# A change to a kernel

A Trainium2 kernel in raw Bass. Each change is traced through the code before it is run; then its result is given, and at the end why.

## The inputs

From the reference program:

~~~python
D_MODEL = 1024
BATCH = 1
SEQ = 256
DEPTH = 2
GRID_W = 64
CTX_LEN = 256
HEAD_DIM = 64
ATTN_WIDTH = D_MODEL // 2
N_Q_HEADS = ATTN_WIDTH // HEAD_DIM
N_KV_HEADS = N_Q_HEADS // 4
GQA_GROUP = N_Q_HEADS // N_KV_HEADS
KV_WIDTH = N_KV_HEADS * HEAD_DIM
POOL_WINDOWS = (2, 4, 8, 16)
N_POOL_GROUPS = len(POOL_WINDOWS)
POOL_WIDTH = D_MODEL // 4
POOL_GROUP = POOL_WIDTH // N_POOL_GROUPS
N_FOURIER_GROUPS = 4
FOURIER_WIDTH = D_MODEL // 4
FOURIER_GROUP = FOURIER_WIDTH // N_FOURIER_GROUPS
MIX_WIDTH = ATTN_WIDTH + POOL_WIDTH + FOURIER_WIDTH
Q_END = ATTN_WIDTH
K_END = Q_END + KV_WIDTH
KV_END = K_END + KV_WIDTH
POOL_END = KV_END + POOL_WIDTH
IN_WIDTH = POOL_END + FOURIER_WIDTH
D_FF = -(-8 * D_MODEL // (3 * 256)) * 256
Q_BLOCK = 128
ROPE_THETA = 10000.0
EPS = 1e-6
DEPTH_2 = 1
D_MIX = D_MODEL
D_ATT = D_MIX // 2
ATT_HEAD_DIM = 64
ATT_HEADS = D_ATT // ATT_HEAD_DIM
D_MLSTM = D_MIX - D_ATT
MLSTM_HEADS = 4
MLSTM_HEAD_DIM = D_MLSTM // MLSTM_HEADS
def setup_inputs(seed=0):
    out = dict(first_inputs(seed))
    for name, value in second_inputs(seed + 1).items():
        if name != "x":
            out[name + "_2"] = value
    return out
def setup_inputs(seed=0):
    import zlib
    import numpy as np
    out = dict(_drawn_inputs(seed))
    spreads = {}
    factors = {'b_ada': 2.732,
     'g_mix': 4.772,
     'g_ffn': 2.847,
     'q_gain': 8.0,
     'k_gain': 8.0,
     'pool_scale': 6.508,
     'b_ada_2': 3.596,
     'norm1_g_2': 8.0,
     'conv_b_2': 64.0,
     'attn_out_g_2': 8.0,
     'mlstm_out_g_2': 8.0,
     'norm2_g_2': 8.0,
     'b_rg_2': 8.0,
     'b_re_2': 34.337,
     'norm_f_g_2': 8.755}
    for name, (base, spread) in spreads.items():
        noise = np.random.default_rng([zlib.crc32(name.encode()), seed]).standard_normal(out[name].shape)
        drawn = base * np.exp(spread * noise) if base else spread * noise
        out[name] = jnp.asarray(drawn.astype(out[name].dtype))
    for name, factor in factors.items():
        out[name] = (out[name] * factor).astype(out[name].dtype)
    return out
~~~

## The kernel

This version passes the check below. Parts that the changes do not touch are left out, as marked.

~~~python
import numpy as np
import concourse.bass as bass
from concourse import mybir
F32 = mybir.dt.float32
F32R = mybir.dt.float32r
BF16 = mybir.dt.bfloat16
I32 = mybir.dt.int32
U32 = mybir.dt.uint32
ALU = mybir.AluOpType
ACT = mybir.ActivationFunctionType
AX = mybir.AxisListType
D = 1024
KT = 8
NEG = -1.0e30
EPS = 1e-6
HALF = 11
# ... lines 17 to 23 left out
V_N1, V_N2, V_NF, V_CW, V_CB, V_AG, V_MG = 56, 64, 72, 80, 112, 120, 124
# ... lines 25 to 27 left out
S_ID, S_BD, S_COS, S_SIN = 0, 128, 256, 512
S_END = 768
B_R2, B_TRI, B_TRIT, B_SLT, B_IOTA, B_FREQ, B_MOD, B_PICK, B_PMOD = 0, 128, 384, 512, 640, 896, 897, 1025, 1281
B_END = 1282
def constants():
# ... lines 33 to 78 left out
    res[:, S_COS:S_SIN] = np.cos(ang)
    res[:, S_SIN:S_END] = np.sin(ang)
# ... lines 81 to 86 stand in the diff
    two[:, B_IOTA:B_FREQ] = np.arange(256)
    two[:, B_PMOD] = i % CAP
# ... lines 89 to 95 left out
KB = 1024
BASE = 16512
SLOTS = 8
# ... lines 99 to 101 left out
        self.slot, self.landed, self.fill, self.used, self.after = slot, landed, fill, None, None
class Ring:
    def __init__(self, n):
        self.n, self.i, self.held, self.counts, self.inside, self.loads = n, 0, set(), [0] * n, [None] * n, []
    def plan(self, fill, hold=False, parts=1):
        while self.i % self.n in self.held:
            self.i += 1
        k = self.i % self.n
        self.i += 1
        if hold:
            self.held.add(k)
        self.counts[k] += 16 * parts
        load = Load(k, self.counts[k], fill)
        load.after, self.inside[k] = self.inside[k], load
        self.loads.append(load)
        return load
class Tile:
    def __init__(self, parts, n, N, pair=None):
        self.parts, self.n, self.N, self.out, self.pair, self.bank, self.after = parts, n, N, None, pair, None, None
def fm(ap, k):
    return ap.rearrange("p (k n) -> p k n", k=k)
def block_program(nc, A):
    def sem(name):
        return nc.alloc_semaphore(name)
    def at(name, shape, dt, off):
        return nc.alloc_sbuf_tensor_at(name, shape, dt, offset=BASE + off)
    oX, oH, oG, oR, oZ, oS, oW = 0, 16 * KB, 48 * KB, 92 * KB, 156 * KB, 176 * KB, 176 * KB + 9888
    o2 = oG + 16 * KB
    XT = at("XT", [128, KT, 512], F32, oX)
    HH = at("HH", [128, KT, 512], F32R, oH)
    HL = at("HL", [128, KT, 512], F32R, oH + 16 * KB)
    GH = at("GH", [128, HALF, 512], F32R, oG)
    GL = at("GL", [128, HALF, 512], F32R, oG + 22 * KB)
    R = [at(f"R{i}", [128, 2048], F32, oR + 8 * KB * i) for i in range(SLOTS)]
    WH = [at(f"WH{i}", [128, HALF, 128], F32R, oW + i * 11264) for i in range(2)]
    WL = [at(f"WL{i}", [128, HALF, 128], F32R, oW + i * 11264 + 5632) for i in range(2)]
    QT = at("QT", [128, 4, 512], F32, oZ)
    KTr = at("KTr", [128, 512], F32, oZ + 8 * KB)
    Z = at("Z", [128, 4, 640], F32, oZ + 10 * KB)
    TMP = [at(f"TMP{i}", [128, 512], F32, oZ + 2 * KB * i) for i in range(8)]
    RES = at("RES", [128, S_END], F32, oS)
    ONES = at("ONES", [128, 128], F32, oS + 3072)
    VEC = at("VEC", [128, 304], F32, oS + 3584)
# ... lines 145 to 147 left out
    ST = at("ST", [128, 48], F32, oS + 8640)
    EB = at("EB", [128, 8], F32, oS + 8832)
# ... lines 150 to 152 left out
    ZT = [at(f"ZT{i}", [128, 512], F32, oG + 2 * KB * i) for i in range(3)]
    HSQ = [at(f"HSQ{q}", [128, 512], F32, oG + 6 * KB + 2 * KB * q) for q in range(5)]
    RSQ = at("RSQ", [128, 512], F32, oG + 22 * KB)
    RSK = at("RSK", [32, 512], F32, oG + 24 * KB)
# ... lines 157 to 162 left out
    PT = [at(f"PT{i}", [128, 4, 256], F32, oH + 24 * KB + 4 * KB * i) for i in range(2)]
    M2H = at("M2H", [128, 8, 256], F32R, oG)
    M2L = at("M2L", [128, 8, 256], F32R, oG + 8 * KB)
    QKM = at("QKM", [128, 8, 259], F32, o2)
    QK2 = at("QK2", [128, 8, 256], F32, o2 + 8320)
# ... lines 168 to 174 stand in the diff
    POSI = at("POSI", [128, 256], I32, oZ + 11 * KB)
    QA = at("QA", [128, 4, 256], F32, oZ)
    KA = at("KA", [128, 4, 256], F32, oZ + 4 * KB)
    VA = at("VA", [128, 2, 512], F32, oZ + 8 * KB)
    VM = at("VM", [128, 2, 512], F32, oZ + 12 * KB)
    OM = at("OM", [128, 4, 256], F32, oZ + 16 * KB)
    ZU = [XT[:, 0, 256:512], at("ZU1", [128, 256], F32, oG + 2 * KB)[:, :]]
# ... lines 182 to 187 stand in the diff
    QW = at("QW", [128, 4, 128], F32, oZ + 8 * KB)
    KW = at("KW", [128, 4, 128], F32, oZ + 10 * KB)
    CN = at("CN", [128, 4, 129], F32, oG + 4 * KB)
    HN = at("HN", [128, 4, 2, 128], F32, oG + 12 * KB)
    DN = at("DN", [128, 4, 256], F32, o2)
    JK = XT[:, 0, 256:512]
    AO = [XT[:, 1 + p, 256:512] for p in range(4)]
# ... lines 195 to 209 left out
    SLOT = [at(f"SLOT{i}", [128, 2, 256], F32, oH + 16 * KB + 2 * KB * i) for i in range(2)]
    SB_T = [at(f"SBT{i}", [128, 256], F32, oH + 20 * KB + KB * i) for i in range(3)]
    U = [at(f"U{i}", [128, 256], F32, oH + 23 * KB + KB * i) for i in range(2)]
    SIL = at("SIL", [128, 4, 32], F32, oH + 25 * KB)
    HT = [at(f"HT{i}", [128, 4, 32], F32, oH + 26 * KB + 512 * i) for i in range(2)]
    Y = [at(f"Y{i}", [128, 256], F32, oH + 27 * KB + KB * i) for i in range(2)]
    ZERO = at("ZERO", [128, 512], BF16, oH + 30 * KB)
    SS = at("SS", [128, 2, 4], F32, oH + 29 * KB)
    RS = at("RS", [128, 2], F32, oH + 29 * KB + 64)
    JUNK = [at(f"JUNK{i}", [128, 256], F32, oH + 16 * KB + KB * i) for i in range(8)]
    OUT = at("OUT", [128, 2, 1024], F32, oR + 24 * KB)
    PS = [nc.alloc_psum_tensor(f"ps{i}", [128, 512], F32) for i in range(8)]
    ident = RES[:, S_ID:S_BD]
    bd = RES[:, S_BD:S_COS]
# ... lines 224 to 227 left out
    d_res, d_vec, d_wp, d_two, d_wr, d_out = (sem(n) for n in ("d_res", "d_vec", "d_wp", "d_two", "d_wr", "d_out"))
# ... lines 229 to 232 left out
    s_wh, s_wl, s_mm, s_xr = (sem(n) for n in ("s_wh", "s_wl", "s_mm", "s_xr"))
    s_evi, s_ztr, s_z = (sem(n) for n in ("s_evi", "s_ztr", "s_z"))
    s_hsq, s_hnm, s_hln, s_hex, s_hnd, s_rp, s_rope = (
        sem(n) for n in ("s_hsq", "s_hnm", "s_hln", "s_hex", "s_hnd", "s_rp", "s_rope"))
    s_sco, s_max, s_ex, s_rcp, s_nrm, s_tn, s_pt, s_pv = (
# ... lines 238 to 240 left out
    s_tab, s_cs, s_cv, s_cvs, s_gt, s_ao, s_m2h, s_m2l, s_mla, s_mld, s_mlp = (
# ... lines 242 to 244 left out
    s_mc, s_mn, s_num, s_hq, s_hr, s_hf, s_mt = (sem(n) for n in ("s_mc", "s_mn", "s_num", "s_hq", "s_hr", "s_hf", "s_mt"))
    s_cvt, s_warm, s_wd = sem("s_cvt"), sem("s_warm"), sem("s_wd")
    s_kq, s_hbc, s_hpk = sem("s_kq"), sem("s_hbc"), sem("s_hpk")
    s_ints, s_join, s_fsq, s_fr, s_fo = (sem(n) for n in ("s_ints", "s_join", "s_fsq", "s_fr", "s_fo"))
    ring = Ring(SLOTS)
# ... lines 250 to 269 left out
        return ring.plan(fill, parts=3)
    def const_load(name, n):
        return ring.plan(lambda e, k: e.dma_start(R[k][:, 0:n], A[name]).then_inc(d_ring[k], 16), hold=True)
    tiles, ada = [], []
# ... lines 274 to 282 left out
    def plan_tiles(src, cols, N, fill=0, each=8):
# ... lines 284 to 297 left out
        load = ring.plan(fill, parts=2)
        for x in range(2):
            tiles.append(Tile([(load, 128 * x, 8)], 128, N, pair=x))
        load.used = (s_wl, len(tiles))
    tok = [token_load("x"), token_load("ctx")]
    for load in tok:
        load.used = (s_xt, 8)
    plan_ada(8)
    consts, first_of = [], {}
    for i in range(2):
        N = 512 if i == 0 else 256
        first_of["in", i] = len(tiles)
        more = 2 if i == 0 else 0
# ... lines 311 to 322 left out
        for load in consts[i]:
# ... lines 324 to 330 left out
        ring.held = set()
        for half in range(2):
# ... lines 333 to 344 left out
            for c in range(4):
                pair = [(down_load(A["w_down"][i], HALF * half + k0, kn, 256 * c), kn) for k0, kn in ((0, 6), (6, 5))]
                for j in range(2):
                    tiles.append(Tile([(load, 128 * j, kn) for load, kn in pair], 128, N))
# ... lines 349 to 359 stand in the diff
        if name == "g":
            load = column_load(A["w_in_2"][0], 3584, 8)
# ... lines 362 to 367 left out
        load.used = (s_wl, len(tiles))
# ... lines 369 to 375 stand in the diff
        for j in range(10):
            tiles[first_of["in", i] + j].out = (s_evi, 10 * i + j + 1)
    XR = {("out", 0): 0, ("down", 0, 0): 16, ("down", 0, 1): 32, ("out", 1): 48, ("down", 1, 0): 56, ("down", 1, 1): 64,
          "out2": 72}
    for key, n0 in XR.items():
# ... lines 381 to 404 left out
        tile.bank = t % 4 if j < 0 else j if j < 4 else (j - 4) % 3 if j < N_IN2 else (j - N_IN2) % 4
        tile.after = last_in.get(tile.bank)
# ... lines 407 to 409 left out
    def bank_of(t):
        return PS[tiles[t].bank]
    def rows(ap, pattern, **kw):
        return ap.rearrange(pattern, **kw)
    one, two = "(a p) -> a p", "l (a p) -> (l a) p"
# ... lines 415 to 428 left out
        for dst, src in vector_rows[odd::2]:
# ... lines 430 to 474 left out
        load, k = ada[a], a % 8
# ... lines 476 to 490 left out
        elif b in (5, 8):
# ... lines 492 to 507 left out
        bias = VEC[:, col:col + 16].rearrange("p (g j) -> p g j", g=4).unsqueeze(3).to_broadcast([128, 4, 4, 3])
# ... lines 509 to 533 left out
    def pe_sum(e, n, k, N):
        e.wait_ge(s_sqd if k % 2 else s_sqa, 4 * n + k // 2 + 1)
        e.matmul(PS[5][:, 0:N], ONES[:, :], TMP[k % 4][:, 0:N], start=(k == 0), stop=(k == KT - 1)).then_inc(s_sum, 1)
# ... lines 537 to 546 left out
    def act_norm(e, n, N, pooled, cols, shift, dst=None):
# ... lines 548 to 564 left out
    def dve_norm(e, n, N, scale, split=True, t0=None):
# ... lines 566 to 599 left out
    IN_ROOMS = more_rooms("WI", oG + 22 * KB, oG + 30 * KB)
    GU_ROOMS = more_rooms("WG", oG + 14 * KB, oG + 36 * KB)
# ... lines 602 to 621 stand in the diff
            n_dve += 1
# ... lines 623 to 626 left out
    def views(t, k0, load, col, K, room):
# ... lines 628 to 631 left out
        if tile.pair is None:
            ncol = load_cols(load, K)
            return fm(R[load.slot][:, 0:K * ncol], K)[:, :, col:col + tile.n], room[:, k0:k0 + K, 0:tile.n]
# ... lines 635 to 640 stand in the diff
        e.wait_ge(d_ring[load.slot], load.landed)
        w, H = views(t, 0, load, col, K, room[t][0])
        e.tensor_copy(H, w).then_inc(s_wd, 1)
    def act_split(e, t):
        if t == first_third:
            e.wait_ge(*third.after.used)
        if room[t][2]:
            e.wait_ge(s_mm, room[t][2])
        k0 = 0
        for load, col, K in tiles[t].parts:
# ... lines 651 to 658 left out
        for load, col, K in tiles[t].parts:
# ... lines 660 to 671 left out
    bank_free = {}
    def pe_tile(e, t, xh, xl, ready, mid=None):
        tile, b = tiles[t], bank_of(t)
        n, N = tile.n, tile.N
# ... lines 676 to 713 left out
    def pe_linear(e, t0, n, xh, xl, ready, after=None, mid=None):
        for j in range(n):
            if t0 not in fours:
                pe_tile(e, t0 + j, xh, xl, ready if j == 0 else None)
            elif j == 0:
                pe_four(e, t0, xh, xl, ready)
            elif j >= 4:
                pe_tile(e, t0 + j, xh, xl, None, None if mid is None else lambda: mid(j))
            if after is not None:
                after(j)
    def linear(split, e, t0, n, after=None, begun=0, then=None):
        for t in range(t0 + begun, t0 + 1):
            split(e, t)
        done = max(begun, 1)
        for j in range(n):
# ... lines 729 to 741 stand in the diff
        linear(act_split, e, t0, n, after, begun, then)
    def dve_linear(e, t0, n, after=None, begun=0, then=None):
        linear(dve_split, e, t0, n, after, begun, then)
# ... lines 745 to 748 left out
    def dve_residual(e, t, key, i, j, gate, streams):
        e.wait_ge(s_mm, t + 1)
        for s in range(streams):
            sl = slice(256 * s, 256 * s + 256)
# ... lines 753 to 755 left out
    def late(j, add):
        if j:
            add(j - 1)
        if j == KT - 1:
            add(j)
# ... lines 761 to 763 left out
    def act_in(e, i, j):
        t = first_of["in", i] + j
        N = tiles[t].N
        e.wait_ge(s_mm, t + 1)
        if j == 0:
            dst = KTr[:, 0:N]
        elif j in ROW_OF:
# ... lines 771 to 797 left out
        src, n = head_job(i, q)
# ... lines 799 to 809 left out
        root, sums = (RSQ[:, 0:n], PS[4][:, 0:n]) if queries else (RSK[:, :], PS[5][0:32, :])
        c = 4 * i + 2 * queries
        e.wait_ge(s_hnm, 2 * i + 1 + queries)
        e.activation(root, sums, ACT.Ln, bias=EB[0:128 if queries else 32, 0:1], scale=1.0 / 64).then_inc(s_kq, 1)
        e.wait_ge(s_kq, c + 1)
        e.activation(root, root, ACT.Exp, scale=-0.5).then_inc(s_kq, 1)
# ... lines 816 to 839 left out
        src, n = head_job(i, q)
# ... lines 841 to 855 left out
    def dve_rope(e, r, dst, straight, turned, cos, sin, a):
        e.tensor_tensor(a[:, 0:256], turned, sin, ALU.mult).then_inc(s_rope, 1)
        e.tensor_tensor(dst, straight, cos, ALU.mult).then_inc(s_rope, 1)
        e.wait_ge(s_rope, 3 * r + 2)
        e.tensor_tensor(dst, dst, a[:, 0:256], ALU.add).then_inc(s_rope, 1)
# ... lines 861 to 992 left out
        bank = PS[4 + m % 2]
# ... lines 994 to 1012 left out
        A, s = steps[x - 2]
# ... lines 1014 to 1089 left out
    def dve_divide2(e, s):
# ... lines 1091 to 1095 left out
        for g in range(2):
            v = 48 + 2 * s + g
            e.wait_ge(s_rcp, v + 1)
# ... lines 1099 to 1106 stand in the diff
            for j in range(a + 1):
                last = e.transpose(PS[6][:, 256 * g + 128 * j:256 * g + 128 * j + 128], P2[v % 4][:, 128 * j:128 * j + 128], ident)
            last.then_inc(s_tn, 1)
    def act_turned2(e, s):
# ... lines 1111 to 1114 left out
        for g in range(2):
            e.activation(PT2[g][:, 0:a + 1, 128 * a:128 * a + 128], PS[6][:, 256 * g:256 * g + n].rearrange("p (j n) -> p j n", n=128),
# ... lines 1117 to 1123 stand in the diff
            for j in range(n):
                for g in range(2):
                    c = 128 * m + 64 * g
                    mm = e.matmul(PS[7][64 * g:64 * g + 64, lo:hi], VA[:, j, c:c + 64], PT2[g][:, j, lo:hi], start=(j == 0),
                                  stop=(j == n - 1))
                    if hi == 256 and j == 1:
                        mm.then_inc(s_pv, 1)
    def act_out2(e, m):
        e.wait_ge(s_pv, 24 + 2 * m + 2)
        e.activation(AO[m], PS[7][:, 0:256], ACT.Copy).then_inc(s_ao, 1)
    def pool_squares_a(e):
        for m in range(4):
            e.wait_ge(s_ao, m + 1)
            e.tensor_tensor(SQ[m // 2][:, 256 * (m % 2):256 * (m % 2) + 256], AO[m], AO[m], ALU.mult).then_inc(s_hsq, 1)
    def pe_sums_a(e):
# ... lines 1139 to 1158 stand in the diff
            e.wait_ge(s_gl, o - 2)
        if scale is None:
            e.tensor_copy(t[:, 0:256], bank[:, 0:256]).then_inc(s_ot, 1)
        else:
            e.tensor_scalar(t[:, 0:256], bank[:, 0:256], scale, None, ALU.mult).then_inc(s_ot, 1)
# ... lines 1164 to 1166 left out
    def dve_out(e, o, bank, m, lo, scale=None):
# ... lines 1168 to 1192 left out
        for o, (S, x) in enumerate(MIX[i]):
# ... lines 1194 to 1223 left out
        for o, (S, x) in enumerate(MIX[i]):
# ... lines 1225 to 1235 left out
        for o, (S, x) in enumerate(MIX[i]):
# ... lines 1237 to 1247 left out
        N, g = tiles[t].N, 11 * (2 * i + half) + m
# ... lines 1249 to 1261 left out
        N, g = tiles[t].N, 11 * (2 * i + half) + m
# ... lines 1263 to 1286 left out
        N = 512 if i == 0 else 256
# ... lines 1288 to 1291 left out
        def sums(n, key):
            def after(j):
                fills = GAP.get(n, ()) if j == KT - 1 else ()
                for a in fills[0:2]:
                    pe_fill(e, a)
                late(j, lambda k: pe_sum(e, n, k, N))
                for a in fills[2:]:
                    pe_fill(e, a)
            return after
# ... lines 1301 to 1310 left out
        N, ns = (512, 2) if i == 0 else (256, 1)
        t0 = first_of["in", i]
# ... lines 1313 to 1322 left out
        def sums(n, key):
            def add(k):
                if k % 2 == 0:
                    x_done(e, key, k, ns)
                act_square(e, n, k, N)
            return add
# ... lines 1329 to 1344 left out
    def dve_layer(e, i):
        N, ns = (512, 2) if i == 0 else (256, 1)
        t0 = first_of["in", i]
# ... lines 1348 to 1354 left out
        def residual(key, gate, n=None):
# ... lines 1356 to 1359 left out
            def after(j):
# ... lines 1361 to 1384 left out
    def pool_second(e):
# ... lines 1386 to 1400 stand in the diff
        e.wait_ge(s_tab, 2)
# ... lines 1402 to 1408 left out
        for q, (c, src) in enumerate(((c1, ang), (c2, rr), (c3, rr))):
# ... lines 1410 to 1427 left out
    def act_copy2(e, j):
# ... lines 1429 to 1431 left out
        e.wait_ge(s_mm, t + 1)
        src = bank_of(t)[:, 0:256]
        if name == "qa":
            e.activation(QA[:, m, :], src, ACT.Copy, scale=0.125).then_inc(s_evi, 1)
        elif name == "ka":
            e.activation(KA[:, m, :], src, ACT.Copy).then_inc(s_evi, 1)
# ... lines 1438 to 1445 stand in the diff
            n, c = conv_of[j]
            e.activation(QKM[:, c, 3:259], src, ACT.Copy).then_inc(s_cv, 1)
            e.activation(QK2[:, c, :], src, ACT.Identity, bias=VEC[:, V_CB + c:V_CB + c + 1],
                         scale=VEC[:, V_CW + 24 + c:V_CW + 24 + c + 1]).then_inc(s_cv, 1)
# ... lines 1450 to 1459 left out
    def act_silu2(e, h):
        e.wait_ge(s_cvt, 6 * h + 6)
        for c in (h, 4 + h):
            e.activation(QK2[:, c, :], QK2[:, c, :], ACT.Silu).then_inc(s_cvs, 1)
# ... lines 1464 to 1476 stand in the diff
        e.wait_ge(s_ztr, 10 + q + 1)
# ... lines 1478 to 1496 stand in the diff
        e.wait_ge(s_cs, 2)
# ... lines 1498 to 1504 stand in the diff
            pe_gate_columns(e)
# ... lines 1506 to 1510 left out
        if 0 <= j - 11 < 8:
# ... lines 1512 to 1523 stand in the diff
            pe_state(e, STAGE2.index(j))
        if j in STAGE3:
            pe_heads(e, STAGE3.index(j))
    def act_in2_end(e, j):
# ... lines 1528 to 1530 left out
        if 0 <= j - 11 < 8:
# ... lines 1532 to 1545 stand in the diff
            act_silu2(e, 0)
# ... lines 1547 to 1558 stand in the diff
    def dve_in2_end(e, j):
        if j == 5:
# ... lines 1561 to 1602 stand in the diff
        e.wait_ge(*done)
        e.activation(M2H[:, m, :], src, ACT.Copy).then_inc(s_m2h, 1)
    def dve_mixed2(e, m, src):
        e.wait_ge(s_m2h, m + 1)
        e.tensor_tensor(M2L[:, m, :], src, M2H[:, m, :].bitcast(F32), ALU.subtract).then_inc(s_m2l, 1)
    ab, cum, mm_ = (XT[0:4, 5 + j, 256:512] for j in range(3))
    lf, bb, em, nm, wi = ab, GI[:, :], GF[:, :], ab, cum
    def act_gates(e):
        e.wait_ge(s_gt, 2)
        e.activation(ab, GF[:, :], ACT.Abs).then_inc(s_mla, 1)
        e.wait_ge(s_mla, 1)
        e.activation(ab, ab, ACT.Exp, scale=-1.0).then_inc(s_mla, 1)
        e.wait_ge(s_mla, 2)
        e.activation(ab, ab, ACT.Ln, bias=ONES[0:4, 0:1]).then_inc(s_mla, 1)
    def act_gate_exps(e):
        e.wait_ge(s_mld, 9)
# ... lines 1619 to 1629 stand in the diff
    def act_head_squares(e, h):
        e.wait_ge(s_num, 5 * h + 5)
        if h:
            e.wait_ge(s_hq, 2 * h)
# ... lines 1634 to 1644 stand in the diff
        e.wait_ge(s_mla, 3)
        e.scalar_tensor_tensor(lf, GF[:, :], 0.0, ab, ALU.min, ALU.subtract).then_inc(s_mld, 1)
        e.wait_ge(s_mld, 1)
        for c in range(2):
            sl = slice(128 * c, 128 * c + 128)
            e.tensor_tensor_scan(cum[:, sl], ones4, lf[:, sl], 0.0, ALU.mult, ALU.add).then_inc(s_mld, 1)
    def dve_gate_scan(e):
        e.wait_ge(s_mld, 3)
# ... lines 1653 to 1657 left out
    def dve_gate_rest(e):
        e.wait_ge(s_mld, 6)
        e.tensor_tensor_scan(mm_[:, 128:256], bb[:, 128:256], bb[:, 128:256], S1[:, 0:1], ALU.max, ALU.max).then_inc(s_mld, 1)
        e.wait_ge(s_mld, 7)
        e.tensor_scalar(nm, mm_, -1.0, None, ALU.mult).then_inc(s_mld, 1)
        e.tensor_tensor(em, cum, mm_, ALU.add).then_inc(s_mld, 1)
    def dve_gate_columns(e):
# ... lines 1665 to 1679 stand in the diff
    def dve_heads(e, h):
        d, bound = ST[:, 2 * h:2 * h + 2], BC[:, 8:16].rearrange("p (c h) -> p c h", c=2)[:, :, h]
        e.wait_ge(s_mn, h + 1)
        e.tensor_tensor(d, PS[5][:, 256:258], bound, ALU.max).then_inc(s_num, 1)
        e.wait_ge(s_num, 5 * h + 1)
        e.scalar_tensor_tensor(d, PS[5][:, 256:258], -1.0, d, ALU.mult, ALU.max).then_inc(s_num, 1)
        e.wait_ge(s_num, 5 * h + 2)
        e.reciprocal(d, d).then_inc(s_num, 1)
        e.wait_ge(s_num, 5 * h + 3)
        for c in range(2):
# ... lines 1690 to 1707 stand in the diff
        last.then_inc(s_mlp, 1)
    def pe_decay(e):
        e.wait_ge(s_mld, 8)
        e.wait_ge(s_tab, 17)
        e.wait_ge(s_ex, 64)
        for h in range(4):
            mm = e.matmul(PS[4 + h // 2][:, 256 * (h % 2):256 * (h % 2) + 256], SEL[:, h, :], nm, start=True, stop=True)
# ... lines 1715 to 1721 left out
    def pe_weighted(e, h):
        e.wait_ge(*((s_mld, 12 + 3 * h) if h else (s_ao, 4)))
        e.wait_ge(s_cvs, 2 * h + 2)
        for c in range(2):
            sl = slice(128 * c, 128 * c + 128)
            last = e.matmul(PS[7][:, sl], QK2[:, 4 + h, sl], QK2[:, h, sl], start=True, stop=True)
        last.then_inc(s_mlp, 1)
# ... lines 1729 to 1743 stand in the diff
            if c:
                e.matmul(PS[5][:, sl], QW[:, h, :], CN[:, h, 0:128], start=False, stop=True)
        for c in range(2):
            sl = slice(128 * c, 128 * c + 128)
# ... lines 1748 to 1751 left out
    def pe_head_turn(e, h):
        e.wait_ge(s_hf, 2 * h + 2)
        for c in range(2):
            last = e.transpose(PS[TURN_BANK[h]][:, 128 * c:128 * c + 128], HN[:, h, c, :], ident)
        last.then_inc(s_mt, 1)
    def mixed2(k):
        return (s_m2l, k + 1)
# ... lines 1759 to 1780 stand in the diff
            if k % 2 == 0:
                x_done(e, "out2", k, 1)
# ... lines 1783 to 1786 left out
    def dve_second(e):
        dve_norm(e, 4, 256, one_scale(4, 8, V_N1), t0=first_of["in2"])
# ... lines 1789 to 1803 stand in the diff
        def add(k):
# ... lines 1805 to 1807 left out
        def after(j):
# ... lines 1809 to 1811 left out
        dve_norm(e, 5, 256, one_scale(5, 32, V_N2), split=False)
# ... lines 1813 to 1840 left out
    LOADS = 6
    def expert_view(b, j):
        src = w_src[(0, 1, 0, 1, 2, 2)[j]]
# ... lines 1844 to 1848 left out
        src, kn = expert_view(b, j)
        load = ring.plan(lambda e, k: e.dma_start(fm(R[k][:, :], kn), src).then_inc(d_ring[k], 16))
        load.used = (X0.used, LOADS * b + j + 1)
# ... lines 1852 to 2055 left out
        S, g = SLOT[B % 2], X.base // BATCH + B
# ... lines 2057 to 2083 left out
        slot, count, value = X.rooms[LOADS * b + j]
# ... lines 2085 to 2221 left out
        more = e.value_load(INTS[0:1, 30:31], min_val=0, max_val=N_EXTRA)
# ... lines 2223 to 2352 left out
~~~

## The check

Each version is built for the chip and then run in the instruction-level simulator with its race detector on. The run must end, and the outputs must be finite and agree with the reference within bounds. A version can fail by a data race, a semaphore race, a deadlock, NaN or inf, wrong values, a read of memory that it has not written, or a refusal by the build. The simulator fills memory that was never written with NaN and refuses most reads of bytes that still belong to an earlier tile.

## Change 1, to the kernel above

~~~diff
--- before.py
+++ after.py
@@ -81,6 +81,7 @@
     two = np.zeros((128, B_END))
     i = np.arange(128)
     two[:, B_R2:B_TRI] = r2.T
+    two[:, B_TRI:B_TRI + 128] = i[:, None] % 32 == 16 * (i[None, :] // 64)
     two[:, B_TRI + 128:B_TRIT] = np.where(i[None, :] <= i[:, None], 0, NEG)
     two[:, B_TRIT:B_SLT] = np.where(i[:, None] <= i[None, :], 0, NEG)
     two[:, B_SLT:B_IOTA] = i[:, None] < i[None, :]
@@ -168,7 +169,6 @@
     TWO = at("TWO", [128, B_END], F32, o2 + 16512)
     GI = at("GI", [4, 256], F32, o2 + 23712)
     GF = at("GF", [4, 256], F32, o2 + 24736)
-    BG = at("BG", [4, 2], F32, o2 + 25760)
     SEL = at("SEL", [4, 4, 128], F32, o2 + 25792)
     BC = at("BC", [128, 16], F32, o2 + 27840)
     S1 = at("S1", [4, 1], F32, o2 + 27904)
@@ -182,6 +182,7 @@
     RT2 = [at(f"RTA{j}", [128, 256], F32, oG + KB * j) for j in range(2)]
     P2 = [at(f"PB{j}", [128, 256], F32, oG + (4 + j) * KB) for j in range(4)]
     PT2 = [at(f"PTB{j}", [128, 2, 256], F32, oG + (8 + 2 * j) * KB) for j in range(2)]
+    RSA = at("RSA", [128, 256], F32, oG + 7 * KB)
     SQ = [at(f"SQ{j}", [128, 512], F32, oG + (12 + 2 * j) * KB) for j in range(2)]
     WT = at("WT", [128, 4, 256], F32, oZ)
     SWt = at("SWt", [128, 4, 256], F32, oZ + 4 * KB)
@@ -349,11 +350,9 @@
                     for load, _ in pair:
                         load.used = (s_wl, len(tiles))
     first_of["in2"] = len(tiles)
-    pieces = [("qa", m) for m in range(4)] + [("ka", m) for m in range(4)] + [("va", m) for m in range(4)] + [("g", 0)]
-    for h in range(4):
-        pieces += [(n, h) for n in ("q", "v", "k")]
-    pieces += [("o", h) for h in range(4)]
-    third = ring.plan(None, hold=True, parts=0)
+    pieces = [("qa", m) for m in range(4)] + [("g", 0)] + [(n, m) for n in ("ka", "va", "v") for m in range(4)]
+    pieces += [(n, h) for h in range(4) for n in ("q", "k")] + [("o", h) for h in range(4)]
+    third, fourth = (ring.plan(None, hold=True, parts=0) for _ in range(2))
     column_of = {"qa": 0, "ka": 512, "va": 1024, "q": 1536, "k": 2048, "v": 2560, "o": 3072}
     halves = {}
     for j, (name, m) in enumerate(pieces):
@@ -369,7 +368,8 @@
     N_IN2 = len(pieces)
     first_of["out2"] = len(tiles)
     plan_tiles(A["w_out_2"][0], [128 * m for m in range(8)], 256)
-    third.used = (s_mm, first_of["out2"] + 3)
+    third.used = (s_mm, first_of["out2"])
+    fourth.used = (s_mm, first_of["out2"] + 3)
     ring.held = set()
     N_TILES = len(tiles)
     for i in range(2):
@@ -602,20 +602,25 @@
     IN2_ROOMS = more_rooms("WJ", oG + 8 * KB, oG + 16 * KB)
     fours = {first_of["in", 0]: IN_ROOMS, first_of["in", 1]: IN_ROOMS, first_of["gu", 0, 0]: GU_ROOMS,
              first_of["gu", 1, 0]: GU_ROOMS, first_of["in2"]: IN2_ROOMS}
-    W3 = (at("W3H", [128, 8, 128], F32R, oR + 8 * KB * third.slot), at("W3L", [128, 8, 128], F32R, oR + 8 * KB * third.slot + 4 * KB))
-    fours[first_of["out2"]] = [None, (at("WOH", [128, 8, 128], F32R, oH), at("WOL", [128, 8, 128], F32R, oH + 4 * KB))]
-    in_turn = [(WH[0], WL[0]), (WH[1], WL[1]), W3]
+    def held(tag, load):
+        return [at(f"{tag}{x}", [128, 8, 128], F32R, oR + 8 * KB * load.slot + 4 * KB * y) for y, x in enumerate("HL")]
+    OUT2_ROOMS = [held("WQ", fourth)] + [[at(f"WO{j}{x}", [128, 8, 128], F32R, oH + 8 * KB * j + 4 * KB * y)
+                                          for y, x in enumerate("HL")] for j in range(4)]
+    in_turn = [(WH[0], WL[0]), (WH[1], WL[1]), held("WP", third)]
     room, x, users = {}, 0, [0, 0, 0]
-    first_third = first_of["in2"] + 4
+    first_third, t2 = first_of["in2"] + 5, first_of["out2"]
+    fours[t2] = OUT2_ROOMS
     for t in range(N_TILES):
         t0 = t - 2 if t - 2 in fours else t - 3 if t - 3 in fours else None
-        if t0 is not None and fours[t0][t - t0 - 2] is not None:
+        if t2 + 2 <= t < t2 + 7:
+            room[t] = (*OUT2_ROOMS[t - t2 - 2], t2 if t > t2 + 2 else 0)
+        elif t0 is not None:
             room[t] = (*fours[t0][t - t0 - 2], t0)
-            continue
-        x = 2 if t == first_third else x % (3 if first_third < t < first_of["out2"] + 3 else 2)
-        room[t] = (*in_turn[x], users[x])
-        users[x] = t + 1
-        x += 1
+        else:
+            x = 2 if t == first_third else x % (3 if first_third < t < t2 else 2)
+            room[t] = (*in_turn[x], users[x])
+            users[x] = t + 1
+            x += 1
     high, n_act, n_dve = {}, 0, 0
     for t in range(N_TILES):
         if t - 2 in fours or t - 3 in fours:
@@ -635,6 +640,8 @@
         return (R[load.slot][:, :].rearrange("p (k h n) -> p k h n", k=8, h=2)[:, :, :, 64 * tile.pair:64 * tile.pair + 64],
                 room[:, 0:8, :].rearrange("p k (h n) -> p k h n", h=2))
     def dve_high(e, t):
+        if t == t2 + 2:
+            e.wait_ge(*fourth.after.used)
         if room[t][2]:
             e.wait_ge(s_mm, room[t][2])
         load, col, K = tiles[t].parts[0]
@@ -729,13 +736,15 @@
             ahead = j + 1 if t0 not in fours else j + 4 if j < 2 else j + 1
             if t0 == first_of["in2"]:
                 ahead = j + 4 if j < 3 else j + 2
+            elif t0 == t2:
+                ahead = j + 4
             while done < min(ahead + 1, n):
                 split(e, t0 + done)
                 done += 1
             if j == n - 1 and then is not None:
                 split(e, then)
             if j >= n - 2 and t0 == first_of["in2"]:
-                split(e, first_of["out2"] + j - n + 2)
+                split(e, t2 + j - n + 2)
             if after is not None:
                 after(j)
     def act_linear(e, t0, n, after=None, begun=0, then=None):
@@ -1099,8 +1108,7 @@
             e.tensor_scalar(P2[v % 4][:, 0:n], P2[v % 4][:, 0:n], stats(v)[:, 2:3], None, ALU.mult).then_inc(s_nrm, 1)
     def pe_turn2(e, s):
         a = s % 2
-        if s:
-            e.wait_ge(s_pt, 48 + 2 * s)
+        e.wait_ge(*((s_pt, 48 + 2 * s) if s else (s_rope, 54)))
         for g in range(2):
             v = 48 + 2 * s + g
             e.wait_ge(s_nrm, v + 1)
@@ -1117,7 +1125,7 @@
                          ACT.Copy).then_inc(s_pt, 1)
     def pe_values2(e, m):
         e.wait_ge(s_pt, 48 + 4 * m + 4)
-        e.wait_ge(s_z, 14)
+        e.wait_ge(s_z, 10 + m + 1)
         if m:
             e.wait_ge(s_ao, m)
         for lo, hi, n in ((0, 128, 1), (128, 256, 2)):
@@ -1139,20 +1147,22 @@
         e.wait_ge(s_mld, 12)
         for m in range(4):
             e.wait_ge(s_hsq, 10 + m + 1)
-            c = slice(256 * (m % 2), 256 * (m % 2) + 256)
-            e.matmul(PS[4 + m // 2][:, c], bd, SQ[m // 2][:, c], start=True, stop=True).then_inc(s_hnm, 1)
-    def act_roots_a(e):
-        for x in range(2):
-            e.wait_ge(s_hnm, 4 + 2 * x + 2)
-            e.activation(SQ[x][:, :], PS[4 + x][:, :], ACT.Ln, bias=EB[:, 0:1], scale=1.0 / 64).then_inc(s_hln, 1)
-        for x in range(2):
-            e.wait_ge(s_hln, x + 1)
-            e.activation(SQ[x][:, :], SQ[x][:, :], ACT.Exp, scale=-0.5).then_inc(s_hex, 1)
+            last = e.matmul(PS[4][32 * m:32 * m + 32, 0:256], bd[:, 0:128:4], SQ[m // 2][:, 256 * (m % 2):256 * (m % 2) + 256],
+                            start=True, stop=True)
+        last.then_inc(s_hnm, 1)
+    def pe_spread_a(e):
+        e.wait_ge(s_hex, 1)
+        e.wait_ge(s_mld, 24)
+        for m in range(4):
+            r, bank = slice(32 * m, 32 * m + 32), PS[4 + 3 * (m // 2)]
+            mm = e.matmul(bank[:, 256 * (m % 2):256 * (m % 2) + 256], TWO[r, B_TRI:B_TRI + 128], RSA[r, :], start=True, stop=True)
+            if m % 2:
+                mm.then_inc(s_hbc, 1)
     def dve_norms_a(e):
         for m in range(4):
-            e.wait_ge(s_hex, m // 2 + 1)
-            e.scalar_tensor_tensor(AO[m], AO[m], VEC[:, V_AG + m:V_AG + m + 1], SQ[m // 2][:, 256 * (m % 2):256 * (m % 2) + 256],
-                                   ALU.mult, ALU.mult).then_inc(s_hnd, 1)
+            e.wait_ge(s_hbc, 7 + m // 2)
+            e.scalar_tensor_tensor(AO[m], AO[m], VEC[:, V_AG + m:V_AG + m + 1],
+                                   PS[4 + 3 * (m // 2)][:, 256 * (m % 2):256 * (m % 2) + 256], ALU.mult, ALU.mult).then_inc(s_hnd, 1)
     def dve_out_copy(e, o, bank, scale=None):
         t = MU[o % 3]
         if o >= 3:
@@ -1386,15 +1396,15 @@
         e.wait_ge(s_mx, 30)
         e.dma_start(POSI[:, :], A["positions_2"][0].partition_broadcast(128)).then_inc(d_two, 16)
         e.dma_start(EB[:, 2:4], A["k_two"][:, B_FREQ:B_FREQ + 2]).then_inc(d_two, 16)
+        for j in range(2):
+            e.dma_start(EB[0:4, 4 + j:5 + j], A["b_gate_2"][0][4 * j:4 * j + 4].rearrange("(h o) -> h o", o=1)).then_inc(d_two, 16)
         e.wait_ge(s_mm, first_of["in2"])
         e.dma_start(TWO[:, :], A["k_two"]).then_inc(d_two, 16)
-        for j in range(2):
-            e.dma_start(BG[:, j:j + 1], A["b_gate_2"][0][4 * j:4 * j + 4].rearrange("(h o) -> h o", o=1)).then_inc(d_two, 16)
     LIM = 3.1415925
     ang, nn, rr, rc, mk = (TMP[j][:, 256:512] for j in range(5))
     cos2, sin2 = cos1, sin1
     def dve_angles(e):
-        e.wait_ge(d_two, 32)
+        e.wait_ge(d_two, 64)
         e.tensor_copy(ang, POSI[:, :]).then_inc(s_tab, 1)
         e.wait_ge(s_tab, 1)
         e.tensor_scalar(ang, ang, EB[:, 2:3], None, ALU.mult).then_inc(s_tab, 1)
@@ -1438,8 +1448,8 @@
         elif name in ("va", "v"):
             q = ROWS2[j]
             if q >= 2:
-                e.wait_ge(s_ztr, 10 + (q - 1 if q < 4 else q))
-            e.activation(ZU[q % 2 if q < 4 else 0], src, ACT.Copy).then_inc(s_evi, 1)
+                e.wait_ge(s_ztr, 10 + q - 1)
+            e.activation(ZU[q % 2], src, ACT.Copy).then_inc(s_evi, 1)
         elif name == "o":
             e.activation(OM[:, m, :], src, ACT.Copy).then_inc(s_evi, 1)
         else:
@@ -1464,13 +1474,9 @@
     def pe_rows2(e, j):
         q = ROWS2[j]
         e.wait_ge(*tiles[first_of["in2"] + j].out)
-        e.wait_ge(*((s_z, 10 + q) if q else (s_rope, 54)))
-        if q == 5:
-            e.wait_ge(s_mld, 10)
-        elif q == 7:
-            e.wait_ge(s_mla, 14)
+        e.wait_ge(*((s_z, 10 + q) if q else (s_rope, 48)))
         for a in range(2):
-            last = e.transpose(PS[3][:, 128 * a:128 * a + 128], ZU[q % 2 if q < 4 else 0][:, 128 * a:128 * a + 128], ident)
+            last = e.transpose(PS[3][:, 128 * a:128 * a + 128], ZU[q % 2][:, 128 * a:128 * a + 128], ident)
         last.then_inc(s_ztr, 1)
     def dve_rows2(e, j):
         q = ROWS2[j]
@@ -1478,19 +1484,19 @@
         e.tensor_copy((VA if q < 4 else VM)[:, :, 128 * (q % 4):128 * (q % 4) + 128],
                       PS[3][:, 0:256].rearrange("p (a n) -> p a n", n=128)).then_inc(s_z, 1)
     def dve_gates(e):
-        t = first_of["in2"] + 12
+        t = first_of["in2"] + 4
         e.wait_ge(s_mm, t + 1)
         for x, dst in enumerate((GI, GF)):
-            e.tensor_scalar(dst[:, :], bank_of(t)[32 * x:32 * x + 4, 0:256], BG[:, x:x + 1], None, ALU.add).then_inc(s_gt, 1)
+            e.tensor_scalar(dst[:, :], bank_of(t)[32 * x:32 * x + 4, 0:256], EB[0:4, 4 + x:5 + x], None, ALU.add).then_inc(s_gt, 1)
     def pe_rotary2(e, m):
         e.wait_ge(s_evi, 20 + 4 + m + 1)
         e.wait_ge(d_two, 80)
-        if m:
-            e.wait_ge(s_rope, 30 + 6 * m)
+        if m >= 2:
+            e.wait_ge(s_rope, 30 + 6 * (m - 1))
         else:
             e.wait_ge(*tiles[first_of["in2"] + 3].out)
         for x, src in enumerate((QA, KA)):
-            last = e.matmul(PS[3][:, 256 * x:256 * x + 256], TWO[:, B_R2:B_R2 + 128], src[:, m, :], start=True, stop=True)
+            last = e.matmul(PS[3 + 3 * (m % 2)][:, 256 * x:256 * x + 256], TWO[:, B_R2:B_R2 + 128], src[:, m, :], start=True, stop=True)
         last.then_inc(s_rp, 1)
     def dve_rotary2(e, m):
         e.wait_ge(s_rp, 6 + m + 1)
@@ -1498,7 +1504,8 @@
         for x, src in enumerate((QA, KA)):
             if m:
                 e.wait_ge(s_rope, 30 + 3 * (2 * m + x - 1))
-            dve_rope(e, 10 + 2 * m + x, src[:, m, :], src[:, m, :], PS[3][:, 256 * x:256 * x + 256], cos2, sin2, RT2[x])
+            dve_rope(e, 10 + 2 * m + x, src[:, m, :], src[:, m, :], PS[3 + 3 * (m % 2)][:, 256 * x:256 * x + 256], cos2, sin2,
+                     RT2[x])
     STAGE1, STAGE2, STAGE3 = (22, 23, 24, 26), (23, 24, 25, 27), (24, 25, 26, 28)
     def pe_in2_end(e, j):
         if j == 18:
@@ -1512,12 +1519,14 @@
             pe_turn2(e, j - 11)
         if j in (13, 15, 17, 19):
             pe_values2(e, (j - 13) // 2)
-        if 5 <= j < 9:
-            pe_rotary2(e, j - 5)
+        if 6 <= j < 10:
+            pe_rotary2(e, j - 6)
         if j - 1 in ROWS2:
             pe_rows2(e, j - 1)
-        if j == 21:
+        if j == 22:
             pe_sums_a(e)
+        elif j == 27:
+            pe_spread_a(e)
         if j in STAGE1:
             pe_weighted(e, STAGE1.index(j))
         if j in STAGE2:
@@ -1532,14 +1541,12 @@
             act_turned2(e, j - 11)
         if j in (14, 16, 18, 20):
             act_out2(e, (j - 14) // 2)
-        if j == 13:
+        if j == 5:
             act_gates(e)
-        elif j == 17:
+        elif j == 9:
             act_gate_exps(e)
         elif j == 19:
             act_decay(e)
-        elif j == 22:
-            act_roots_a(e)
         if j in STAGE2:
             act_state(e, STAGE2.index(j))
         if j == 21:
@@ -1547,12 +1554,12 @@
             act_silu2(e, 1)
         elif j == 23:
             act_silu2(e, 2)
+        elif j == 25:
+            act_silu2(e, 3)
+            act_head_squares(e, 0)
         elif j == 26:
-            act_silu2(e, 3)
-        if j in (25, 26, 27):
-            act_head_squares(e, j - 25)
-        if j == 27:
-            act_head_roots(e, 0, 3)
+            act_head_squares(e, 1)
+            act_roots(e)
         elif j == 28:
             e.wait_ge(s_evi, 40)
             e.activation(OM[:, :, :], OM[:, :, :], ACT.Sigmoid).then_inc(s_mla, 1)
@@ -1561,42 +1568,42 @@
             e.memset(QKM[:, :, 0:3], 0.0).then_inc(s_tab, 1)
             for h in range(4):
                 e.tensor_scalar(SEL[:, h, :], ONES[0:4, :], ident[0:4, h:h + 1], None, ALU.mult).then_inc(s_tab, 1)
-        if 6 <= j < 10:
-            dve_rotary2(e, j - 6)
+        if 7 <= j < 11:
+            dve_rotary2(e, j - 7)
         if j == 18:
             dve_gate_columns(e)
         if j - 1 in ROWS2:
             dve_rows2(e, j - 1)
         if j in conv_of:
             dve_taps(e, j)
-        elif j == 12:
+        elif j == 4:
             dve_gates(e)
         if 0 <= j - 9 < 8:
             dve_max2(e, j - 9)
         if 0 <= j - 10 < 8:
             dve_divide2(e, j - 10)
-        if j == 14:
+        if j == 6:
             dve_gate_sums(e)
-        elif j == 15:
+        elif j == 7:
             dve_gate_scan(e)
-        elif j == 16:
+        elif j == 8:
             dve_gate_rest(e)
         elif j == 18:
             dve_decay(e)
-        elif j == 24:
+        elif j == 27:
+            dve_high(e, t2 + 2)
             dve_norms_a(e)
-        elif j == 25:
             for m in range(4):
                 e.wait_ge(s_hnd, 10 + m + 1)
                 e.tensor_copy(M2H[:, m, :], AO[m]).then_inc(s_m2h, 1)
-        elif j == 26:
             for m in range(4):
                 dve_mixed2(e, m, AO[m])
+        elif j == 28:
+            dve_high(e, t2 + 3)
+            dve_head_scale(e, 0)
+            dve_head_scale(e, 1)
         if j in STAGE1:
             dve_weighted(e, STAGE1.index(j))
-        if j == 28:
-            for h in range(3):
-                dve_head_scale(e, h)
         if j in STAGE3:
             dve_heads(e, STAGE3.index(j))
     def act_mixed2(e, m, src, done):
@@ -1619,11 +1626,9 @@
         e.activation(em, em, ACT.Exp, scale=-1.0).then_inc(s_mla, 1)
         e.activation(wi[:, 0:128], mm_[:, 128:256], ACT.Exp, bias=S1[:, 0:1], scale=-1.0).then_inc(s_mla, 1)
     def act_decay(e):
-        for h in range(4):
-            e.wait_ge(s_mld, 11 + h // 2)
-            for c in range(2):
-                sl = slice(128 * c, 128 * c + 128)
-                e.activation(WT[:, h, sl], WT[:, h, sl], ACT.Exp, bias=BC[:, 4 * c + h:4 * c + h + 1]).then_inc(s_mla, 1)
+        for x in range(2):
+            e.wait_ge(s_mld, 11 + x)
+            e.activation(WT[:, 2 * x:2 * x + 2, :], WT[:, 2 * x:2 * x + 2, :], ACT.Exp).then_inc(s_mla, 1)
     def act_state(e, h):
         e.wait_ge(s_mc, h + 1)
         e.activation(CN[:, h, :], PS[3][:, 256:385], ACT.Copy).then_inc(s_mla, 1)
@@ -1634,11 +1639,20 @@
         for c in range(2):
             e.activation(JK[:, 128 * c:128 * c + 128], HN[:, h, c, :], ACT.Square, accum_out=ST[:, 8 + 2 * h + c:9 + 2 * h + c])\
                 .then_inc(s_hq, 1)
-    def act_head_roots(e, h0, h1):
-        ss, n0 = ST[:, 8 + 2 * h0:8 + 2 * h1], 2 if h0 else 0
-        e.wait_ge(s_hq, 2 * h1)
+    def act_roots(e):
+        e.wait_ge(s_hnm, 5)
+        e.activation(RSA[:, :], PS[4][:, 0:256], ACT.Ln, bias=EB[:, 0:1], scale=1.0 / 64).then_inc(s_hln, 1)
+        act_head_log(e, 0)
+        e.wait_ge(s_hln, 1)
+        e.activation(RSA[:, :], RSA[:, :], ACT.Exp, scale=-0.5).then_inc(s_hex, 1)
+        act_head_exp(e, 0)
+    def act_head_log(e, h):
+        ss = ST[:, 8 + 2 * h:12 + 2 * h]
+        e.wait_ge(s_hq, 2 * h + 4)
         e.activation(ss, ss, ACT.Ln, bias=EB[:, 0:1], scale=1.0 / 128).then_inc(s_hr, 1)
-        e.wait_ge(s_hr, n0 + 1)
+    def act_head_exp(e, h):
+        ss = ST[:, 8 + 2 * h:12 + 2 * h]
+        e.wait_ge(s_hr, h + 1)
         e.activation(ss, ss, ACT.Exp, scale=-0.5).then_inc(s_hr, 1)
     def dve_gate_sums(e):
         ones4 = ONES[0:4, 0:128]
@@ -1665,15 +1679,19 @@
         e.wait_ge(s_mlp, 1)
         e.tensor_copy(BC[:, :], PS[3][:, 0:16]).then_inc(s_mld, 1)
     def dve_decay(e):
+        e.wait_ge(s_mld, 10)
         for x in range(2):
             e.wait_ge(s_mlp, 2 + x)
-            e.tensor_tensor(WT[:, 2 * x:2 * x + 2, :].rearrange("p h (c n) -> p (h c) n", c=2),
-                            PS[4 + x][:, :].rearrange("p (b n) -> p b n", n=128),
-                            TWO[:, B_TRIT:B_TRIT + 128].unsqueeze(1).to_broadcast([128, 4, 128]), ALU.add).then_inc(s_mld, 1)
+            for h in (2 * x, 2 * x + 1):
+                for c in range(2):
+                    sl, p = slice(128 * c, 128 * c + 128), 256 * (h % 2) + 128 * c
+                    last = e.scalar_tensor_tensor(WT[:, h, sl], PS[4 + x][:, p:p + 128], BC[:, 4 * c + h:4 * c + h + 1],
+                                                  TWO[:, B_TRIT:B_TRIT + 128], ALU.add, ALU.add)
+            last.then_inc(s_mld, 1)
     K_SCALE = float(128 ** -0.5)
     def dve_weighted(e, h):
         e.wait_ge(s_mlp, 6 + 2 * h)
-        e.wait_ge(s_mla, 7 + 2 * h)
+        e.wait_ge(s_mla, 6 + h // 2)
         e.tensor_tensor(QW[:, h, :], QK2[:, h, 128:256], PS[6][:, 128 * h:128 * h + 128], ALU.mult).then_inc(s_mld, 1)
         e.tensor_scalar(KW[:, h, :], PS[7][:, 256:384], WT[:, h, 127:128], K_SCALE, ALU.mult, ALU.mult).then_inc(s_mld, 1)
         e.scalar_tensor_tensor(SWt[:, h, :], PS[7][:, 0:256], K_SCALE, WT[:, h, :], ALU.mult, ALU.mult).then_inc(s_mld, 1)
@@ -1690,18 +1708,18 @@
             e.tensor_scalar(HN[:, h, c, :], PS[5][:, 128 * c:128 * c + 128], ST[:, 2 * h + c:2 * h + c + 1], None, ALU.mult)\
                 .then_inc(s_num, 1)
     def dve_head_scale(e, h):
-        e.wait_ge(s_hr, 2 if h < 3 else 4)
+        e.wait_ge(s_hr, 2 + 2 * (h // 2))
         for c in range(2):
             e.tensor_scalar(HN[:, h, c, :], HN[:, h, c, :], ST[:, 8 + 2 * h + c:9 + 2 * h + c], None, ALU.mult).then_inc(s_hf, 1)
-    TURN_BANK = (4, 6, 7, 5)
+    TURN_BANK = (6, 4, 7, 5)
     def dve_gated(e, h):
         e.wait_ge(s_mt, h + 1)
-        e.wait_ge(s_mla, 18)
+        e.wait_ge(s_mla, 12)
         e.scalar_tensor_tensor(DN[:, h, :], PS[TURN_BANK[h]][:, 0:256], VEC[:, V_MG + h:V_MG + h + 1], OM[:, h, :], ALU.mult,
                                ALU.mult).then_inc(s_mld, 1)
     def pe_gate_columns(e):
         e.wait_ge(s_mla, 5)
-        e.wait_ge(s_z, 15)
+        e.wait_ge(s_z, 18)
         for x, src in enumerate((bb, em)):
             for c in range(2):
                 last = e.transpose(PS[3][:, 8 * x + 4 * c:8 * x + 4 * c + 4], src[:, 128 * c:128 * c + 128], ident[0:4, 0:4])
@@ -1729,15 +1747,15 @@
         e.transpose(PS[7][:, 256:384], QK2[:, 4 + h, 0:128], ident).then_inc(s_mlp, 1)
     def pe_state(e, h):
         e.wait_ge(s_mld, 14 + 3 * h)
-        e.wait_ge(s_z, 17 if h == 0 else 18)
         if h:
-            e.wait_ge(s_mla, 13 + h)
+            e.wait_ge(s_mla, 7 + h)
         e.matmul(PS[3][:, 256:384], KW[:, h, :], VM[:, 0, 128 * h:128 * h + 128], start=True, stop=True)
         e.matmul(PS[3][:, 384:385], KW[:, h, :], ONES[:, 0:1], start=True, stop=True).then_inc(s_mc, 1)
     def pe_heads(e, h):
         e.wait_ge(s_mld, 15 + 3 * h)
-        e.wait_ge(s_mla, 14 + h)
-        e.wait_ge(*((s_num, 5 * h) if h else (s_hln, 2)))
+        e.wait_ge(s_mla, 8 + h)
+        if h:
+            e.wait_ge(s_num, 5 * h)
         for c in range(2):
             sl = slice(128 * c, 128 * c + 128)
             e.matmul(PS[5][:, sl], SWt[:, h, sl], VM[:, c, 128 * h:128 * h + 128], start=True, stop=(c == 0))
@@ -1759,22 +1777,24 @@
     def pe_second(e):
         pe_linear(e, first_of["in2"], N_IN2, hh, hl, waiting(e, normed(4)), lambda j: pe_in2_end(e, j))
         def ready(k):
-            if k == 1:
-                for h in range(3):
-                    pe_head_turn(e, h)
-            elif k == 5:
-                pe_head_turn(e, 3)
+            for h in {1: (0, 1), 5: (2, 3)}.get(k, ()):
+                pe_head_turn(e, h)
             e.wait_ge(*mixed2(k))
-        bank_free[first_of["out2"] + 3] = (s_mla, 17)
-        pe_linear(e, first_of["out2"], 8, lambda k, N: M2H[:, k, :], lambda k, N: M2L[:, k, :], ready,
-                  lambda j: late(j, lambda k: pe_sum(e, 5, k, 256)))
+        def sums(j):
+            if j >= 4:
+                pe_sum(e, 5, 2 * j - 8, 256)
+                pe_sum(e, 5, 2 * j - 7, 256)
+        bank_free[t2 + 3] = (s_mla, 11)
+        pe_linear(e, t2, 8, lambda k, N: M2H[:, k, :], lambda k, N: M2L[:, k, :], ready, sums)
     def act_second(e):
         act_split(e, first_of["in2"] + 1)
         act_rstd(e, 4, 256, 4)
         act_norm(e, 4, 256, False, 256, lambda k: MOD[:, 2, k, V2:V2 + 1])
         act_linear(e, first_of["in2"], N_IN2, lambda j: act_in2_end(e, j), begun=4)
+        act_head_squares(e, 2)
         act_head_squares(e, 3)
-        act_head_roots(e, 3, 4)
+        act_head_log(e, 2)
+        act_head_exp(e, 2)
         for h in range(4):
             act_mixed2(e, 4 + h, DN[:, h, :], (s_mld, 25 + h))
         def add(k):
@@ -1789,15 +1809,15 @@
         for t in range(first_of["in2"] + 1, first_of["in2"] + 4):
             dve_split(e, t)
         dve_linear(e, first_of["in2"], N_IN2, lambda j: dve_in2_end(e, j), begun=4)
-        t2 = first_of["out2"]
-        dve_high(e, t2 + 2)
-        dve_high(e, t2 + 3)
-        for h in range(3):
-            dve_gated(e, h)
+        dve_gated(e, 0)
+        dve_gated(e, 1)
+        dve_mixed2(e, 4, DN[:, 0, :])
+        dve_mixed2(e, 5, DN[:, 1, :])
+        dve_head_scale(e, 2)
         dve_head_scale(e, 3)
-        for h in range(3):
-            dve_mixed2(e, 4 + h, DN[:, h, :])
+        dve_gated(e, 2)
         dve_gated(e, 3)
+        dve_mixed2(e, 6, DN[:, 2, :])
         dve_mixed2(e, 7, DN[:, 3, :])
         dve_split(e, t2 + 2)
         dve_split(e, t2 + 3)
~~~

### Trace

1. Hunks in order.
- Constants: a selector goes into `TWO[:, B_TRI:B_TRI+128]`.
- Buffers: `BG` is gone and `RSA` is added at oG+7 KiB.
- Pieces are reordered (qa 0-3, g 4, ka 5-8, va 9-12, v 13-16, q/k 17-24, o 25-28), with a second held ring slot `fourth`.
- Rooms: out2 tiles +2..+6 get rooms in `fourth` and oH..oH+32 KiB. `dve_high` and `linear` follow.
- `pe_turn2`, `pe_values2`: new wait values. Norm of AO: one bank of sums, `RSA`, then `pe_spread_a` into banks 4 and 7.
- DMA: gate bias goes to `EB[0:4,4:6]`. Row turns use both `ZU`; rotary uses banks 3 and 6.
- Stage times move. Decay bias moves to DVE. Head roots go in pairs. `TURN_BANK`, `s_mla` numbers and `sums` change.

2. Selector and sums. `bd[:, 0:128:4]` has 32 columns. Column j samples block column 4j, so rows 32m..32m+15 of `PS[4]` hold head 2m and rows 32m+16..32m+31 hold head 2m+1. The selector is one where i%32 == 16*(c//64), so columns 0-63 take row 0 and columns 64-127 take row 16. K is 32 at partitions 0, 32, 64 and 96. The values are right. `TWO` ends at o2+16512+5128 = o2+21640, below `GI` at 23712.

3. `RSA` shares 7-8 KiB with `P2[3]` and `M2H[:,7]`. `P2` is last read by turns at j=18; Ln writes `RSA` after `s_hnm` 5 (base 4, one increment), and the sums follow those turns on PE. `M2H[:,7]` waits `s_mld` 28, long after the spread. `CN` ends at oG+4096+2064, below 7 KiB. No overlap in time.

4. Does `pe_spread_a` overwrite live banks? It waits `s_hex` 1, so Ln has read `PS[4]`, and `s_mld` 24 = 12+3*4, so every weighted read of `PS[7]` is done. The DVE norm waits `s_hbc` 7 and 8. The base of 6 is set in left-out lines. m=0 and m=1 use row tiles 0 and 32 and write different columns of `PS[4]` with nothing between them. The Trainium skill's PSUM page says different row tiles may not access one bank at the same time. On the chip this is a hazard; whether the simulator's detector models it between two matmuls of one queue is not shown.

5. Rotary: m=0 uses bank 3 after tile 3's out; m=1 uses bank 6; m=2 waits `s_rope` 36, which is m=0 finished; m=3 waits 42, which is m=1 finished. The first row turn waits 48, so bank 3's m=2 reads are over. `pe_turn2(0)` waits 54, so bank 6's m=3 reads are over. Bank 6's earlier user lies in left-out lines.

6. Row turns: q≥2 copies wait `s_ztr` 10+q-1, which is turn q-2 done, the last reader of `ZU[q%2]`. For q=7 that is 16. `pe_values2(m)` needs only va m, which is `s_z` 11+m. Gate columns wait `s_z` 18, all eight rows, so bank 3 is free and VM is whole before `pe_state`; the removed `s_z` wait is covered.

7. Gates early: g is tile 4, and DVE j=4 gives `s_gt` 2. ACT j=5 gives `s_mla` 3. DVE j=6, 7, 8 bring `s_mld` to 9, and ACT j=9 brings `s_mla` to 5. The d_two loads before `TWO` make 64, which `dve_angles` waits for, and `TWO` makes 80, as `pe_rotary2` waits. `EB` has eight columns, so 4 and 5 exist.

8. Decay: each of four slices per bank adds `BC[:,4c+h]` and the mask, then one Exp per pair. `s_mld` 10 covers the `BC` copy. Only the last of four has the increment; the skill's PSUM page calls the VectorE queue strict FIFO. Counts: 5+2 = 7, states 8..11, sigmoid 12. `pe_state(h)` waits 7+h, `pe_heads(h)` 8+h, weighted 6+h//2, `dve_gated` 12, and bank 3 is released by 11. All agree.

9. Could j=25..28 deadlock? ACT 25 needs `s_cvt` 24 from DVE 24 and `s_num` 5 from DVE 24. ACT 26 needs `s_num` 10 from DVE 25 and `s_hnm` 5 from PE 22. PE 27 needs ACT 26 and weighted(3) from DVE 26, fed by PE 26. DVE 27 needs PE 27. `pe_heads(3)` needs `s_mla` 11 from ACT 27 and `s_num` 15 from DVE 26. No cycle.

10. Rooms in turn: j=5 takes 2, j=27 takes 0, j=28 takes 1. t2 takes 0 and waits tile 27; t2+1 takes 1 and waits tile 28. Both splits sit at j=27 and 28, after those tiles' inputs are ready. Tiles t2+3..t2+6 wait `s_mm` t2, so `HH` and `HL` are dead. Tile t2+2 waits `fourth.after.used`, and that slot is released at t2+3. The rooms reach `ZERO` at oH+30 KiB; its writer is left out.

11. Head roots: log(0) waits `s_hq` 4 and yields `s_hr` 1, then Exp gives 2; log(2) waits 8 and yields 3, then 4. Scale waits 2 or 4. Squares precede scaling. Turns 0 and 1 (banks 6, 4) wait `s_hf` 4, which follows the AO norm reads on DVE. Turns 2 and 3 wait 8. `M2L[:,4..7]` shares bytes with `HN[h]`, and each `dve_mixed2` follows its own `dve_gated`, hence the turn.

12. DVE tail: gated 0,1 need the turns at k=1; mixed 4,5 let k=4,5 run; scale 2,3 precede the turns at k=5, which wait for them. Scales 2 and 3 need only ACT, whose log(2) comes before its `act_mixed2`. The chain closes.

13. Sums: j=4 issues 0 and 1, j=7 issues 6 and 7. Square 4 needs sum 0 from after(4), and squares 6 and 7 need sums 2 and 3 from after(5), which need only squares 2 and 3. Tile 7 needs the residual of tile 3. It moves on. At tile 0, `PS[5]` with turn 3 is read by `dve_gated(3)` before k=7, before any sum.

14. No printed line gives a sure failure. The riskiest new access is the pair of spread matmuls into `PS[4]`; against other engines it is closed by the `s_hex` 1 and `s_mld` 24 waits, while its row tiles stay a doubt. Left-out users of `ZERO`, bank 6 and the `s_hbc` base add some risk. The forecast is a pass.

Verdict before the run: it passes the check (chance of passing: 70 in 100).

### Result

The version failed with a data race.

~~~text
PsumBankConflict: PSUM bank conflict (core 0): PE WRITE(ps4) and the earlier PE WRITE(ps4) both use PSUM bank 4, partitions 0-31, and nothing orders them: the earlier instruction is PE instruction #5678 and engine PE is only synchronized with PE instructions through #5647. PSUM collision: two Tensor Engine matmuls from different row tiles (stationary operands at SBUF partitions 0 and 32, tiling mode 32x128) write the same PSUM bank quadrant (partitions 0-127 and 0-127) without ordering. The PE array runs different row tiles of one tiling mode concurrently; on trn2 this is NRT error 1004 (PSUM_COLLISION) at 4 or more fp32 columns per matmul and silently wrong sums at 1-2 columns.
Prior Instruction I-11924 :  PE Matmult wait:S[s_mld]>=24 out=[dt.float32@ps4_set:[[512, 128], [1, 256]]] in=[dt.float32@RSA_138_set:[[256, 32], [1, 256]], dt.float32@TWO_117_set+128:[[1282, 32], [1, 128]]] start_tensor_calc=True stop_tensor_calc=True tile_size=(32, 128) tile_position=(0, 0) 
Current Instruction I-11925 :  PE Matmult out=[dt.float32@ps4_set+256:[[512, 128], [1, 256]]] in=[dt.float32@RSA_138_set+8192:[[256, 32], [1, 256]], dt.float32@TWO_117_set+41152:[[1282, 32], [1, 128]]] start_tensor_calc=True stop_tensor_calc=True tile_size=(32, 128) tile_position=(32, 0)  update:S[s_hbc]++1
~~~

## Why change 1 failed

Another version passed the same check. Against the failing version:

~~~diff
--- before.py
+++ after.py
@@ -214,7 +214,7 @@
     SIL = at("SIL", [128, 4, 32], F32, oH + 25 * KB)
     HT = [at(f"HT{i}", [128, 4, 32], F32, oH + 26 * KB + 512 * i) for i in range(2)]
     Y = [at(f"Y{i}", [128, 256], F32, oH + 27 * KB + KB * i) for i in range(2)]
-    ZERO = at("ZERO", [128, 512], BF16, oH + 30 * KB)
+    ZERO = at("ZERO", [128, 512], BF16, o2 + 12 * KB)
     SS = at("SS", [128, 2, 4], F32, oH + 29 * KB)
     RS = at("RS", [128, 2], F32, oH + 29 * KB + 64)
     JUNK = [at(f"JUNK{i}", [128, 256], F32, oH + 16 * KB + KB * i) for i in range(8)]
@@ -1150,19 +1150,18 @@
             last = e.matmul(PS[4][32 * m:32 * m + 32, 0:256], bd[:, 0:128:4], SQ[m // 2][:, 256 * (m % 2):256 * (m % 2) + 256],
                             start=True, stop=True)
         last.then_inc(s_hnm, 1)
+    SPREAD_BANK = (4, 7, 6, 5)
     def pe_spread_a(e):
         e.wait_ge(s_hex, 1)
         e.wait_ge(s_mld, 24)
+        e.wait_ge(s_num, 15)
         for m in range(4):
-            r, bank = slice(32 * m, 32 * m + 32), PS[4 + 3 * (m // 2)]
-            mm = e.matmul(bank[:, 256 * (m % 2):256 * (m % 2) + 256], TWO[r, B_TRI:B_TRI + 128], RSA[r, :], start=True, stop=True)
-            if m % 2:
-                mm.then_inc(s_hbc, 1)
+            r = slice(32 * m, 32 * m + 32)
+            e.matmul(PS[SPREAD_BANK[m]][:, 0:256], TWO[r, B_TRI:B_TRI + 128], RSA[r, :], start=True, stop=True).then_inc(s_hbc, 1)
     def dve_norms_a(e):
         for m in range(4):
-            e.wait_ge(s_hbc, 7 + m // 2)
-            e.scalar_tensor_tensor(AO[m], AO[m], VEC[:, V_AG + m:V_AG + m + 1],
-                                   PS[4 + 3 * (m // 2)][:, 256 * (m % 2):256 * (m % 2) + 256], ALU.mult, ALU.mult).then_inc(s_hnd, 1)
+            e.wait_ge(s_hbc, 7 + m)
+            e.scalar_tensor_tensor(AO[m], AO[m], VEC[:, V_AG + m:V_AG + m + 1], PS[SPREAD_BANK[m]][:, 0:256], ALU.mult, ALU.mult)                .then_inc(s_hnd, 1)
     def dve_out_copy(e, o, bank, scale=None):
         t = MU[o % 3]
         if o >= 3:
@@ -1756,6 +1755,8 @@
         e.wait_ge(s_mla, 8 + h)
         if h:
             e.wait_ge(s_num, 5 * h)
+        if h == 3:
+            e.wait_ge(s_hnd, 14)
         for c in range(2):
             sl = slice(128 * c, 128 * c + 128)
             e.matmul(PS[5][:, sl], SWt[:, h, sl], VM[:, c, 128 * h:128 * h + 128], start=True, stop=(c == 0))
~~~

The fault lies in `pe_spread_a`. Its stationary operand is `TWO[r, B_TRI:B_TRI + 128]` and its moving operand is `RSA[r, :]`, with `r = slice(32 * m, 32 * m + 32)`. So m=0 runs in row tile 0 and m=1 in row tile 32, both 32x128. The output is `PS[4 + 3 * (m // 2)]`, so both write bank 4 on all 128 partitions, in columns 0-255 and 256-511. I-11924 waits for `s_mld` 24; I-11925 follows it with no wait. Disjoint columns do not help.

The deciding rule stands in the message and in the Trainium skill's PSUM page: matmuls of different row tiles of one tiling mode may not write one bank × quadrant at once, and software must order them.

`SPREAD_BANK = (4, 7, 6, 5)` gives each row tile its own bank and cures the fault. Bank 5 then needs `s_num` 15 before the spread, for the `dve_heads` reads, and `s_hnd` 14 before `pe_heads(3)` overwrites it.

A chip would be harmed too: the message and that page give error 1004 at 4 or more columns, and each matmul writes 256.

The trace in hindsight. Step 4 went wrong. It reached the very pair: "row tiles 0 and 32 and write different columns of `PS[4]` with nothing between them", and cited the rule. It then set the finding aside because it was unclear "whether the simulator's detector models it". The printed check names a race detector, and the page reports an error on silicon, so two unordered writes to one bank should have decided the forecast. Step 14 reduced it to "a doubt" and named the waits on `s_hex` and `s_mld`. Those order other engines before m=0 and put nothing between m=0 and m=1.

Step 4 also missed that m=2 and m=3 repeat the pattern in `PS[7]`, with row tiles 64 and 96.

Step 10's open point on `ZERO` at oH+30 KiB concerns the low room of tile t2+6, oH+28 to oH+32 KiB. The passing version moves `ZERO` away; whether the overlap fails is not run. Step 11 gives two wait values wrongly: `pe_head_turn` waits for `s_hf` at `2 * h + 2`, so turn 0 waits 2 and turn 2 waits 6; only turn 1 waits 4 and turn 3 waits 8. Its conclusion still holds, because `dve_head_scale(e, 0)` at j=28 already follows the AO norm reads of j=27 on DVE. The other counts that the printed lines allow to be recomputed agree.

To carry over. When a change slices matmul operands at different 32-partition starts, list the row tile and output bank of each neighbouring matmul. Two different row tiles of one tiling mode in one bank and quadrant need a wait or an explicit drain between them, or separate banks, even with disjoint columns and a single PE queue.
